# A change to a kernel

A Trainium2 kernel in Tile. Each change is traced through the code before it is run; then its result is given, and at the end why.

## The inputs

From the reference program:

~~~python
D_MODEL = 1024
BATCH = 1
SEQ = 256
DEPTH = 2
GRID_W = 64
CTX_LEN = 256
NORM_EPS = 1e-6
N_MOD = 6
D_RNN = 1024
LRU_HEADS = 16
LRU_BW = D_RNN // LRU_HEADS
LRU_C = 8.0
CONV_W = 4
CONV_LEFT = 2
RET_HEADS = 8
RET_DK = 64
RET_DV = 128
RET_CHUNK = 128
ATT_HEADS = 16
ATT_KV_HEADS = 4
ATT_HD = 64
ATT_WIN = 128
ATT_BLOCK = 128
ROPE_BASE = 10000.0
N_GROUPS = 4
EXPERTS_PER_GROUP = 8
N_EXPERTS = N_GROUPS * EXPERTS_PER_GROUP
TOP_K = 2
D_EXPERT = 512
MOE_BLOCK = 128
N_BRANCHES = 3
IN_SPLITS = (D_RNN, D_RNN, RET_HEADS * RET_DK, RET_HEADS * RET_DK, RET_HEADS * RET_DV,
             RET_HEADS * RET_DV, ATT_HEADS * ATT_HD, ATT_KV_HEADS * ATT_HD, ATT_KV_HEADS * ATT_HD,
             N_BRANCHES * D_MODEL)
D_IN = sum(IN_SPLITS)
CTX_STATE_PARTS = (0, 3, 4, 7, 8)
kernel_name = 'hybrid_lru_retention_swa_hmoe_dit'
~~~

The reference program's inputs, by name, type and shape:

~~~text
x: float32 [1, 256, 1024]
c: float32 [1, 1024]
ctx: float32 [1, 256, 1024]
c_ctx: float32 [1024]
w_mod: float32 [2, 1024, 6144]
b_mod: float32 [2, 6144]
norm1_g: float32 [2, 1024]
norm2_g: float32 [2, 1024]
w_in: float32 [2, 1024, 9728]
lru_conv_w: float32 [2, 4, 1024]
lru_conv_b: float32 [2, 1024]
lru_wa: float32 [2, 2, 16, 64, 64]
lru_ba: float32 [2, 2, 1024]
lru_wx: float32 [2, 2, 16, 64, 64]
lru_bx: float32 [2, 2, 1024]
lru_lambda: float32 [2, 2, 1024]
ret_lambda: float32 [2, 2, 8]
attn_sink: float32 [2, 16]
w_branch_a: float32 [2, 1024, 1024]
w_branch_b: float32 [2, 1024, 1024]
w_branch_c: float32 [2, 1024, 1024]
w_out: float32 [2, 1024, 1024]
router_group_w: float32 [2, 1024, 4]
router_group_b: float32 [2, 4]
router_expert_w: float32 [2, 1024, 32]
router_expert_b: float32 [2, 32]
expert_w_gate: float32 [2, 32, 1024, 512]
expert_w_up: float32 [2, 32, 1024, 512]
expert_w_down: float32 [2, 32, 512, 1024]
final_norm_g: float32 [1024]
~~~

## The kernel

This version passes the check below. Parts that the changes do not touch are left out, as marked.

~~~python
import collections
import math
from contextlib import ExitStack
import numpy as np
import concourse.bass as bass
import concourse.tile as tile
from concourse import mybir
from concourse._compat import with_exitstack
F32 = mybir.dt.float32
F32R = mybir.dt.float32r
I32 = mybir.dt.int32
AF = mybir.ActivationFunctionType
ALU = mybir.AluOpType
AX = mybir.AxisListType
P = 128
D = 1024
KT = D // P
SEG = 256
# ... lines 19 to 23 left out
NE = 32
DE = 512
CAP = 64
# ... lines 27 to 30 left out
def _const_table():
    f32 = np.float32
    cols, at = [], {}
    def put(name, a):
        a = np.asarray(a, f32).reshape(P, -1)
        at[name] = (sum(c.shape[1] for c in cols), a.shape[1])
# ... lines 37 to 43 left out
    base = np.where((dd < 32)[:, None], row[None, :], col[None, :]).astype(f32)
# ... lines 45 to 66 left out
    put("io", np.broadcast_to(np.arange(1, CAP + 1)[None, :], (P, CAP)))
    put("ip", (p % CAP + 1)[:, None])
    return np.ascontiguousarray(np.concatenate(cols, axis=1)), at
@with_exitstack
def body(ctx: ExitStack, tc: tile.TileContext, A, cst, at, out):
    nc = tc.nc
    sb = ctx.enter_context(tc.tile_pool(name="sb", bufs=1))
    psp = ctx.enter_context(tc.tile_pool(name="psp", bufs=8, space=bass.MemoryType.PSUM))
    BUFS = {"uT": 4, "yhl": 4, "y32": 2, "mg": 2, "raw": 2, "ws": 6, "dc": 1, "t4": 7, "t2": 11, "da": 1}
    SIZE = {"uT": 2048, "yhl": 2048, "y32": 2048, "mg": 2048, "raw": 2048, "ws": 1024, "dc": 2048, "t4": 1024,
            "t2": 512, "da": 640}
    cnt = [0]
    def T(tag, shape, dt=F32, name=None):
        cnt[0] += 1
        n = int(np.prod(shape[1:]))
        if tag in BUFS:
            assert n <= SIZE[tag], (tag, shape)
            return sb.tile(list(shape), dt, tag=tag, bufs=BUFS[tag], name=f"{name or tag}_{cnt[0]}",
                           padded_shape=[P, *shape[1:]] if shape[0] != P else None)
        return sb.tile(list(shape), dt, tag=tag, name=f"{name or tag}_{cnt[0]}")
    def S(shape, dt=F32, name="sm", bufs=2):
        cnt[0] += 1
        return sb.tile(list(shape), dt, tag=name, bufs=bufs, name=f"{name}_{cnt[0]}")
    def PS(shape, name="ps"):
        cnt[0] += 1
        return psp.tile(list(shape), F32, tag="ps", bufs=8, name=f"{name}_{cnt[0]}")
# ... lines 93 to 123 left out
    hd = tc.dram_tile([SEG, D], F32, name="h_dram")
    hx = tc.dram_tile([2 * SEG, D], F32, name="h_mid_dram")
    def src_rows(L, t):
        if L == 0:
            return A["ctx"][0, t * P:(t + 1) * P] if t < 2 else A["x"][0, (t - 2) * P:(t - 1) * P]
        return hd[(t - 2) * P:(t - 1) * P]
    class Dense:
        def __init__(self, seq):
            self.seq, self.at, self.raws, self.parts, self.held = seq, 0, {}, {}, 0
        def halves(self, i, kh):
            self.load(i)
            raw = self.raws[i][:, 4 * kh:4 * kh + 4]
            hi = T("ws", [P, 4, 256], F32R, name="whi")
            lo = T("ws", [P, 4, 256], F32R, name="wlo")
# ... lines 138 to 144 left out
        def load(self, upto):
            for i in range(len(self.raws), min(upto + 1, len(self.seq))):
                w2d, c0 = self.seq[i]
                self.raws[i] = T("raw", [P, 8, 256])
                nc.sync.dma_start(self.raws[i], w2d[:, c0:c0 + 256].rearrange("(k p) n -> p k n", p=P))
# ... lines 150 to 153 left out
        def ahead(self):
            self.load(self.at + 1)
            self.split(self.at)
        def step(self):
# ... lines 158 to 160 left out
            self.load(i + 2)
            self.split(i + 1)
            return self.parts[i]
        def T(self, x, n0, n1):
            xhi, xlo = x
            his, los = self.step()
            ps = [PS([P, n1 - n0], "pT") for _ in range(2)]
            for kh in range(2):
                for j in range(2):
                    for k in range(4):
                        kk = 4 * kh + k
                        wh, wl = his[kh][:, k, j * P:(j + 1) * P], los[kh][:, k, j * P:(j + 1) * P]
                        pe.matmul(ps[j], wh, xhi(kk)[:, n0:n1], start=kk == 0, stop=False)
                        pe.matmul(ps[j], wh, xlo(kk)[:, n0:n1], start=False, stop=False)
                        pe.matmul(ps[j], wl, xhi(kk)[:, n0:n1], start=False, stop=kk == 7)
                    tick()
            return ps
        def first(self, x):
            xhi, xlo = x
            self.load(1)
            ps = [[PS([P, 512], "pT") for _ in range(2)] for _ in range(2)]
            for kh in range(2):
# ... lines 183 to 185 left out
                for c in range(2):
                    hi = T("ws", [P, 4, 256], F32R, name="whi")
                    lo = T("ws", [P, 4, 256], F32R, name="wlo")
# ... lines 189 to 191 left out
                if kh:
                    self.at = 2
                    self.parts = {0: None, 1: None}
                    self.load(3)
# ... lines 196 to 208 left out
        def N(self, x, t0, t1):
# ... lines 210 to 212 left out
            for b in range(t0 // 2, t1 // 2):
# ... lines 214 to 225 left out
    def dense_list(L):
        w, seq = A["w_in"][L], []
# ... lines 228 to 232 left out
        def br(x, nm):
            return [s for dc in range(4) for s in ((w, C_GATE + D * x + 256 * dc), (A[nm][L], 256 * dc))]
# ... lines 235 to 239 left out
        return seq + [(A["w_out"][L], 256 * n) for n in range(4)]
# ... lines 241 to 244 left out
    nc.sync.dma_start(craw[:, 0], A["c"].rearrange("b (p k) -> p (b k)", k=8))
    nc.sync.dma_start(craw[:, 1], A["c_ctx"].rearrange("(p k) -> p k", k=8))
# ... lines 247 to 250 left out
    hs = {}
    for t in range(4):
        hs[t] = T("t4", [P, D], name="h0")
        nc.sync.dma_start(hs[t], src_rows(0, t))
    def load_mod0(i, half, kq, tag):
        w = T(tag, [P, 4, 512], name="wmod")
        nc.sync.dma_start(w, A["w_mod"][0, :, i * D + 512 * half:i * D + 512 * half + 512]
                          .rearrange("(p k) n -> p k n", k=8)[:, 4 * kq:4 * kq + 4])
        return w
    def load_mod(L, i, kq, tag):
        w = T(tag, [P, 2, D], name="wmod")
        nc.sync.dma_start(w, A["w_mod"][L, :, i * D:(i + 1) * D]
                          .rearrange("(p k) n -> p k n", k=8)[:, 2 * kq:2 * kq + 2])
        return w
    def load_bias(L, i):
        bt = T("t2", [P, SEG], name="bmod")
        pool.memset(bt, 0.0)
        for m in range(2):
            src = A["b_mod"][L, i * D:(i + 1) * D]
# ... lines 270 to 276 left out
    rows, lam_all = [T("t2", [96, P], name="rows") for _ in range(DEPTH)], T("t2", [P, 64], name="lam")
    sinkb = sb.tile([P, 32], F32, tag="sinkb", name="sinkb")
    def load_small(n):
        if n == 2:
            for dst, nm in ((lam_all[:, 32:64], "ret_lambda"), (sinkb, "attn_sink")):
                nc.sync.dma_start(dst, bass.AP(tensor=A[nm].tensor, offset=A[nm].offset, ap=[[0, P], [1, 32]]))
            return
        L = 0 if n < 2 else 1
        for o, nr, nm in (((0, 8, "norm1_g"), (8, 32, "lru_conv_w"), (40, 8, "lru_conv_b")) if n == 0 else
# ... lines 286 to 288 left out
            src = A[nm][L] if len(A[nm].shape) == 2 else A[nm][L].rearrange("j d -> (j d)")
            nc.sync.dma_start(rows[L][o:o + nr, :], src.rearrange("(r c) -> r c", c=P))
    for n, tag in enumerate(["yhl"] * 4 + ["y32"] * 2 + ["mg"] * 2):
        half, i, kq = n // 4, 1 - n // 2 % 2, n % 2
        wmod[i, half, kq] = load_mod0(i, half, kq, tag)
# ... lines 294 to 297 left out
        if n in (3, 5):
            dns[0].load(n // 2 - 1)
    vec = []
    def vectors(L):
        ps = PS([P, 96])
# ... lines 303 to 340 left out
    mod_d = [[tc.dram_tile([2, D], F32, name=f"modd{L}_{i}") for i in range(6)] for L in range(DEPTH)]
    modT = [[None] * 6 for _ in range(DEPTH)]
    def mod_vec(L, i):
        ps = PS([P, SEG], "psmod")
        bt = None
        for kh in range(2):
            ws = [load_mod(L, i, 2 * kh + n, "mg") for n in range(2)]
# ... lines 348 to 350 left out
            for k in range(4):
                for g in range(4):
                    tc.keep_in_program_order(
                        pe.matmul(ps[32 * g:32 * g + 32], sT[:, 4 * kh + k], ws[k // 2][:, k % 2, g * SEG:(g + 1) * SEG],
# ... lines 355 to 371 left out
    def mod_half(half):
        pss = [PS([P, P], "psmod") for _ in range(2)]
        for i in (1, 0):
            for kq in range(2):
                w = wmod.pop((i, half, kq))
                for k in range(4):
                    for g in range(4):
                        pe.matmul(pss[i][32 * g:32 * g + 32], sT[:, 4 * kq + k], w[:, k, g * P:(g + 1) * P],
                                  start=kq + k == 0, stop=kq == 1 and k == 3, tile_position=(0, 32 * g))
# ... lines 381 to 389 left out
    def bcast(dst, dram_row):
        nc.sync.dma_start(dst, bass.AP(tensor=dram_row.tensor, offset=dram_row.offset, ap=[[0, P], [1, D]]))
    soon, pend, fills, ticks, rate = collections.deque(), collections.deque(), [iter(())], [0], [1.0]
    def tick():
# ... lines 394 to 396 left out
        for _ in range(int(ticks[0] * rate[0]) - int((ticks[0] - 1) * rate[0])):
# ... lines 398 to 406 left out
    def staged(units, step):
# ... lines 408 to 411 left out
        return [[f for _, _, f in sorted(rows[n], key=lambda r: r[:2])] for n in range(min(rows), max(rows) + 1)]
# ... lines 413 to 418 left out
    def rope_T(ps, scale, n0, kind, name, then=None, dst=None):
        x = T("t2", [P, 512], name=name) if dst is None else dst
        act.activation(x[:, n0:], ps, AF.Copy, scale=scale)
        def rest():
            pr = PS([P, SEG], "prot")
            pe.matmul(pr, C("rot" + kind), x[:, SEG:], start=True, stop=True)
            tmp = T("t2", [P, SEG], name="rtmp")
            dve.tensor_mul(tmp, pr, C("sin" + kind))
            dve.tensor_mul(x[:, SEG:], x[:, SEG:], C("cos" + kind))
            dve.tensor_add(x[:, SEG:], x[:, SEG:], tmp)
# ... lines 429 to 432 left out
    def rms_scale(x, junk):
# ... lines 434 to 436 left out
        rsqrt(rs, ss, 1.0 / D, 1)
        return rs
    def norm1(L, hs):
        xs = {}
        xt = [T("uT", [P, 2, D], name="xn") for _ in range(2)]
        rs = {}
        xs = {t: xt[t // 2][:, t % 2] for t in range(4)}
        if L:
            s4, r4 = S([P, 4, 2], name="n1s", bufs=1), S([P, 4, 1], name="n1r", bufs=1)
            for n in range(2):
                cc = slice(512 * n, 512 * n + 512)
                for t in range(4):
                    act.activation(xs[t][:, cc], hs[t][:, cc], AF.Square, accum_out=s4[:, t, n:n + 1])
            for b in range(2):
                sl = slice(2 * b, 2 * b + 2)
                dve.tensor_reduce(r4[:, sl], s4[:, sl], axis=AX.X, op=ALU.add)
                rsqrt(r4[:, sl], r4[:, sl], 1.0 / D, 2)
            for t in range(4):
                tc.keep_in_program_order(dve.tensor_scalar(xs[t], hs[t], r4[:, t], None, op0=ALU.mult))
        for t in range(0 if L else 5):
            if t < 4:
                rs[t] = rms_scale(hs[t], xs[t])
            if t:
                if t % 2:
                    act.activation(xs[t - 1], hs[t - 1], AF.Copy, scale=rs[t - 1])
                else:
                    dve.tensor_scalar(xs[t - 1], hs[t - 1], rs[t - 1], None, op0=ALU.mult)
        hi, lo = [], []
        for _ in range(2):
            hi.append(T("uT", [P, 4, 512], F32R, name="uhi"))
            lo.append(T("uT", [P, 4, 512], F32R, name="ulo"))
        us, early = {}, modT[L][0] is None
        pss = [PS([P, 4, P], "psu") for _ in range(8)]
# ... lines 470 to 506 left out
    def load_lru_w(L, c):
# ... lines 508 to 512 left out
        for di in range(2):
            for ty, nm in enumerate(("lru_wa", "lru_wx")):
                for par in range(2):
                    nc.sync.dma_start(
                        wb[64 * par:64 * par + 64, :, 2 * di + ty, 64 * par:64 * par + 64],
                        A[nm][L, di, 4 * c + par:4 * c + 4:2].rearrange("k i j -> i k j"))
    def lru(L, dn, u, q0, between):
        vt = vec[L]
        y = [T("y32", [P, 4, 512], name="ya") for _ in range(2)]
# ... lines 522 to 525 left out
    def lru_block(L, dn, x, q0, vt, y, c):
        px, py = dn.first(x) if dn.at == 0 and q0 == 0 else (dn.T(x, 0, 512), None)
# ... lines 528 to 563 left out
        py = py or dn.T(x, q0, 512)
# ... lines 565 to 577 left out
        def scan(kk):
            Tt, Q, G = st["T"], st["Q"], st["G"]
            k, hs = 2 * c + kk, []
            for di in range(2):
# ... lines 582 to 592 left out
                hs.append(h)
            dve.tensor_add(hs[0][:, q0:], hs[0][:, q0:], hs[1][:, q0:])
            dve.scalar_tensor_tensor(y[k // 4][:, k % 4, q0:], hs[0][:, q0:], 0.25, ges[kk], op0=ALU.mult, op1=ALU.mult)
# ... lines 596 to 601 left out
    def retention(L, dn, x, q0):
        t0 = q0 // P
        s0 = q0 // SEG
        nt = 4 - t0
        z, mf, mb = C("z"), C("mf"), C("mb")
        st, H = {}, [{} for _ in range(8)]
# ... lines 608 to 641 left out
        def value(h, ts):
# ... lines 643 to 645 left out
            for t in ts:
                ops = [(d["sA"][:, jt, (t - t0) * P:(t - t0 + 1) * P], jt) for jt in range(2)]
# ... lines 648 to 651 left out
        def norm(h):
# ... lines 653 to 656 left out
            for t in range(t0, 4):
                dve.bn_stats(st6[:, t], py[:, t])
                dve.bn_aggr(mv[:, t], st6[:, t])
            rsqrt(rs[:, t0:], mv[:, t0:, 1:2], 1.0, nt)
            sgh = d["sg"][:, :, hh * P:(hh + 1) * P]
            yc = T("t2", [P, 4, P], name="ryc")
            dve.tensor_sub(yc[:, t0:], py[:, t0:], mv[:, t0:, 0:1].to_broadcast([P, nt, P]))
            dve.tensor_mul(sgh, sgh, rs[:, t0:].to_broadcast([P, nt, P]))
            dve.tensor_mul(sgh, sgh, yc[:, t0:])
        def put(h):
            d, hh = H[h], h % 2
            if "y" not in st:
                st["y"] = [T("y32", [P, 4, 512], name="yb") for _ in range(2)]
            pt = PS([P, 4, P], "pryT")
            for t in range(t0, 4):
                pe.transpose(pt[:, t], d["sg"][:, t - t0, hh * P:(hh + 1) * P], ident)
            act.activation(st["y"][h // 4][:, h % 4, q0:], pt[:, t0:].rearrange("p t n -> p (t n)"), AF.Copy, scale=0.5)
# ... lines 674 to 679 left out
        def keys(c):
            pk = dn.T(x, 0, 512)
            kt = T("t4", [P, 2, 512], name="rk2") if L else [T("t2", [P, 512], name="rk") for _ in range(2)]
# ... lines 683 to 692 left out
        def gates(pr):
            sg = T("t2", [P, 2, 256], name="rg") if L else T("t4", [P, 4, 256], name="rg")
            for b, ps in enumerate(dn.N(x, t0, 4)):
# ... lines 696 to 714 left out
    def attention(L, dn, x, q0):
        t0 = q0 // P
        pk = dn.T(x, 0, 512)
        ks, ys, Q = [], {}, [None] * 4
        def stack(kr, i):
# ... lines 720 to 722 left out
            else:
                kk = [T("t4", [P, 2, 512], F32R, name="ak2") for _ in range(2)]
# ... lines 725 to 734 left out
        for b, ps in enumerate(dn.N(x, 0, 4)):
# ... lines 736 to 783 left out
        def put(G, g, s):
            if "y" not in ys:
                ys["y"] = [T("y32", [P, 4, 512], name="yc") for _ in range(2)]
# ... lines 787 to 800 left out
        for g in range(4):
            for s in range(q0 // SEG, 2):
                G = {}
                for hg in range(4):
                    ds = [{} for _ in range(1 if s == 0 else 2)]
                    def val(G=G, ds=ds, g=g, hg=hg, s=s):
                        value(G, [[ds[0]["pT"][:, 2 * i + kt] for kt in range(2)] for i in range(2)] if s == 0
                              else [[d["pT"][:, kt] for kt in range(4)] for d in ds], g, hg)
                    for i, d in enumerate(ds):
                        more = []
                        if i == len(ds) - 1:
# ... lines 812 to 862 left out
    def out_proj(L, dn, mm, q0, ex):
        t0 = q0 // P
        m2 = T("mg", [P, 2, D], name="mod2")
        for m in range(2 if L == 0 else 1):
            bcast(m2[:, m], mod_d[L][2][m])
        a2 = T("mg", [P, 2, D], name="a2")
        g2 = T("t4", [P, D], name="g2")
        bcast(g2, A["norm2_g"][L])
# ... lines 871 to 873 left out
        hs, vs, ss = {}, {}, S([P, 4, 4], name="vss", bufs=1)
        for t in range(t0, 4):
            hs[t] = T("t4", [P, D], name="h")
            nc.sync.dma_start(hs[t], src_rows(L, t))
        if L == 0:
            v01 = T("uT", [P, 2, D], name="v01")
            vs = {t: v01[:, t] for t in range(2)}
        vs.update((t, T("t4", [P, D], name="v")) for t in (2, 3))
        for nch in range(4):
            ps = dn.N(mm, t0, 4)
            if nch < 2:
                ex.load((7 if nch else 3) if L else (5 if nch else 1))
            for b in range(t0 // 2, 2):
                for i in range(2):
                    t = 2 * b + i
                    tmp = T("t2", [P, 256], name="otmp")
                    cc = slice(256 * nch, 256 * nch + 256)
                    dve.scalar_tensor_tensor(tmp, ps[b - t0 // 2][:, i], 0.5, m2[:, 1 - b, cc], op0=ALU.mult, op1=ALU.mult)
                    dve.tensor_add(hs[t][:, cc], hs[t][:, cc], tmp)
                    q = slice(32 * nch, 32 * nch + 32)
                    dve.tensor_mul(by_block(vs[t])[:, q], hs[t][:, cc].rearrange("p (q k) -> p q k", k=8),
                                   a2[:, 1 - b, cc].rearrange("p (q k) -> p q k", k=8))
                    act.activation(tmp, hs[t][:, cc], AF.Square, accum_out=ss[:, t, nch:nch + 1])
        return hs, vs, ss
    def onehot(R, qd, NTL):
        OH = T("ws", [P, NTL, 4, CAP], F32R, name="OH")
        dve.tensor_tensor(OH, C("io")[:, None, None, :].to_broadcast([P, NTL, 4, CAP]),
                          R[:, :, 4 * qd:4 * qd + 4].unsqueeze(3).to_broadcast([P, NTL, 4, CAP]), op=ALU.is_equal)
        return OH
    def norm2_router(L, vs, ss, q0, ex):
        t0 = q0 // P
        NTL = 4 - t0
        s2, s2n = T("raw", [P, 2, D], name="s2"), T("raw", [P, 2, D], name="s2n")
# ... lines 907 to 909 left out
        da = T("da", [P, 288 + NTL * NE], name="rt")
# ... lines 911 to 913 left out
        nc.sync.dma_start(wr[:, :, 0:4], A["router_group_w"][L].rearrange("(p k) n -> p k n", p=P))
        nc.sync.dma_start(wr[:, :, 4:36], A["router_expert_w"][L].rearrange("(p k) n -> p k n", p=P))
        br = S([P, 36], name="br", bufs=1)
        for o, n, nm in ((0, 4, "router_group_b"), (4, 32, "router_expert_b")):
            s = A[nm][L]
            nc.sync.dma_start(br[:, o:o + n], bass.AP(tensor=s.tensor, offset=s.offset, ap=[[0, P], [1, n]]))
        ex.load(10 if L else 8)
        vh = [T("uT", [P, 2, D], F32R, name="vhi") for _ in range(NTL // 2)]
        vl = [T("uT", [P, 2, D], F32R, name="vlo") for _ in range(NTL // 2)]
        lg = T("t2", [P, NTL, 36], name="lg")
        def part(tl, eng):
            hi, lo, v = vh[tl // 2][:, tl % 2], vl[tl // 2][:, tl % 2], vs[t0 + tl]
# ... lines 926 to 928 left out
        for b in range(t0 // 2, 2):
            sl = slice(2 * b, 2 * b + 2)
            dve.tensor_reduce(rs[:, sl], ss[:, sl], axis=AX.X, op=ALU.add)
            rsqrt(rs[:, sl], rs[:, sl], 1.0 / D, 2)
# ... lines 933 to 935 left out
        for b in range(NTL // 2):
            vT = {}
            for tl in (2 * b, 2 * b + 1):
                for kh in range(2):
                    ps = PS([P, 4, P], "pvT")
                    for k in range(4):
                        kk = 4 * kh + k
                        pe.transpose(ps[:, k], vs[t0 + tl][:, kk * P:(kk + 1) * P], ident)
                    vT[tl, kh] = T("t2", [P, 4, P], name="vT")
                    (dve.tensor_copy if kh and t0 + tl > 1 else act.copy)(vT[tl, kh], ps)
            for tl in (2 * b, 2 * b + 1):
                for k in range(8):
                    pe.matmul(pl[:, tl], vT[tl, k // 4][:, k % 4], wr[:, k], start=k == 0, stop=k == 7)
        for tl in range(NTL - 2):
            part(tl, dve)
# ... lines 951 to 995 left out
        for tl in range(NTL):
            pe.transpose(pt[:, tl], R[:, tl], ident)
# ... lines 998 to 1023 left out
        dve.tensor_scalar(nb, ct, float(CAP), None, op0=ALU.is_gt)
        for m in range(2, NTL * P // CAP):
            dve.tensor_scalar(tm, ct, float(CAP * m), None, op0=ALU.is_gt)
# ... lines 1027 to 1031 left out
        dve.tensor_scalar(bs, bs, float(CAP), float(-CAP), op0=ALU.mult, op1=ALU.add)
        ov = t3(NE, "ov", 1)
        dve.tensor_scalar(ov, R, float(CAP), None, op0=ALU.is_gt)
# ... lines 1035 to 1044 left out
        ni = S([1, 1], I32, name="ni", bufs=1)
        dve.tensor_copy(ni, en[0:1, NE - 1:NE])
        return dict(OH=OH, vh=vh, vl=vl, R=R, RT=RT, W2=W2, V12=V12, w12=w12, en=en, ni=ni, NTL=NTL, t0=t0)
    class Experts:
        def __init__(self, L, slots):
            self.L, self.slots, self.tiles = L, slots, []
# ... lines 1051 to 1058 left out
            self.tags, ring = [], collections.deque(slots)
# ... lines 1060 to 1064 left out
        def load(self, n):
            for i in range(len(self.tiles), min(n, len(self.seq))):
                e, kind, kh = self.seq[i]
                src = A["expert_w_" + kind][self.L, e].rearrange("(p k) n -> p k n", p=P)
                tag, ks = self.tags[i], []
                nt = 2 if tag in ("ws", "t4") else 1
                per = src.shape[1] // 2 // nt
                for t in range(nt):
                    w = T(tag, [P, per, src.shape[2]], name="we")
                    k0 = per * (nt * kh + t)
                    nc.sync.dma_start(w, src[:, k0:k0 + per])
                    ks += [w[:, k] for k in range(per)]
                self.tiles.append(ks)
        def get(self, e0, kind):
            i = self.seq.index((e0, kind, 0))
            self.load(i + 4)
            return [self.tiles[i + g] + self.tiles[i + 2 + g] for g in range(2)]
    def swiglu(pg, pu, wsl, n):
        th = T("t2", [P, DE], name="mth")
        act.activation(th[:n], pg[:n], AF.Tanh, scale=0.5)
        dve.scalar_tensor_tensor(th[:n], th[:n], 1.0, pg[:n], op0=ALU.add, op1=ALU.mult)
        hh = T("t2", [P, DE], name="mh")
# ... lines 1087 to 1089 left out
    def moe(L, r, ex, hs):
        NTL, t0 = r["NTL"], r["t0"]
        vh, vl, R, RT, W2 = r["vh"], r["vl"], r["R"], r["RT"], r["W2"]
        acc, NP = [], NE // 2
        keep = tc.keep_in_program_order
        def mm(*a, **k):
            keep(pe.matmul(*a, **k))
        if L:
            m5 = [T("t4", [P, D], name="mod5") for _ in range(NTL // 2)]
            for m in range(NTL // 2):
                bcast(m5[m], mod_d[L][5][m])
        else:
            for t in range(4):
                nc.sync.dma_start(hx[t * P:(t + 1) * P], hs[t])
        ex.load(len(ex.slots))
        OHs, xTs, sels, sl, hTs, ys = {}, {}, {}, {}, {}, {}
        def select(p):
            sels[p] = T("t2", [NE, 2, CAP], F32R, name="sel")
            dve.tensor_copy(sels[p], ident[:NE, 2 * p:2 * p + 2].unsqueeze(2).to_broadcast([NE, 2, CAP]))
        def gather(qd, kh):
            if kh == 0:
                OHs[qd] = r["OH"] if qd == 0 else onehot(R, qd, NTL)
                xTs[qd] = []
            OHf = OHs[qd].rearrange("p t e s -> p t (e s)")
            xT = T("ws", [P, 4, 256], name="xT")
            xTs[qd].append(xT)
            for kp in (2 * kh, 2 * kh + 1):
                ps = PS([P, 2, 256], "pxT")
                for i in range(2):
                    k = 2 * kp + i
                    n = 0
                    for tl in range(NTL):
                        for vv in (vh, vl):
                            mm(ps[:, i], vv[tl // 2][:, tl % 2, k * P:(k + 1) * P], OHf[:, tl],
                                      start=n == 0, stop=n == 2 * NTL - 1)
                            n += 1
                (act.copy if kp % 2 else dve.tensor_copy)(xT[:, 2 * (kp % 2):2 * (kp % 2) + 2], ps)
        def slots(p):
            e0, pi, OHf = 2 * p, p % 2, OHs[p // 2].rearrange("p t e s -> p t (e s)")
            pw = PS([P, 2, 2], "pwsl")
            for tl in range(NTL):
                mm(pw.rearrange("p e i -> p (e i)"), OHf[:, tl, pi * P:(pi + 1) * P],
                          W2[:, tl, e0:e0 + 2].rearrange("p e i -> p (e i)"), start=tl == 0, stop=tl == NTL - 1)
            wsl = S([P, 1], name="wsl", bufs=2)
            for g in range(2):
                dve.tensor_reduce(wsl[64 * g:64 * g + 64], pw[64 * g:64 * g + 64, g], axis=AX.X, op=ALU.add)
            prb = PS([P, NTL * P], "prb")
            mm(prb, sels.pop(p).rearrange("e g s -> e (g s)"), RT.rearrange("e t n -> e (t n)"),
                      start=True, stop=True)
            OHT = T("t2", [P, NTL * P], F32R, name="OHT")
            dve.tensor_scalar(OHT, prb, C("ip"), None, op0=ALU.is_equal)
            sl[p] = wsl, OHT
        def into(p):
            xT, pgu = xTs[p // 2], []
            for kind in ("gate", "up"):
                wts = ex.get(2 * p, kind)
                ps = PS([P, DE], "p" + kind)
                for k in range(8):
                    if p == 0 and kind == "gate" and k == 4:
                        gather(0, 1)
                    for g in range(2):
                        o = p % 2 * P + 64 * g
                        mm(ps[64 * g:64 * g + 64], xT[k // 4][:, k % 4, o:o + 64],
                                  wts[g][k], start=k == 0, stop=k == 7, tile_position=(0, 64 * g))
                pgu.append(ps)
            if p == 0:
                slots(0)
            hTs[p] = swiglu(*pgu, sl[p][0], P)
        def flip(p):
            pt = PS([P, 4, P], "phT")
            for f in range(4):
                keep(pe.transpose(pt[:, f], hTs[p][:, f * P:(f + 1) * P], ident))
            hTs[p] = T("t2", [P, 4, P], name="hT")
            act.copy(hTs[p], pt)
        def down(p):
            wts, hT = ex.get(2 * p, "down"), hTs.pop(p)
            yh, yl = T("t4", [P, D], F32R, name="myh"), T("t4", [P, D], F32R, name="myl")
            ys[p] = yh, yl
            for half in range(2):
                cc = slice(512 * half, 512 * half + 512)
                pd = PS([P, 512], "pdn")
                for f in range(4):
                    for g in range(2):
                        mm(pd[64 * g:64 * g + 64], hT[:, f, 64 * g:64 * g + 64], wts[g][f][:, cc],
                                  start=f == 0, stop=f == 3, tile_position=(0, 64 * g))
                rows_out(yh[:, cc], yl[:, cc], pd, cc, P)
        def rows_out(yh, yl, pd, cc, n):
            y = pd
            if L:
                y = T("t2", [n, 512], name="my")
                dve.tensor_mul(y, pd, m5[0][:n, cc])
            act.copy(yh, y)
            dve.tensor_sub(yl, y, yh.bitcast(F32))
        def combine(p):
            (yh, yl), OHT = ys.pop(p), sl.pop(p)[1]
            last = p >= NP - 2 and not L
            if p == NP - 2 and not L:
                for tl in range(NTL):
                    a, h = acc[tl // 2][:, tl % 2], hs[t0 + tl]
                    dve.tensor_mul(a, a, m5[1 if t0 + tl < 2 else 0])
                    dve.tensor_add(h, h, a)
            if not acc and not L:
                acc.extend(T("mg", [P, 2, D], name="acc") for _ in range(NTL // 2))
            for half in range(2):
                cc = slice(512 * half, 512 * half + 512)
                for tl in range(NTL):
                    ps = PS([P, 512], "pcb")
                    mm(ps, OHT[:, tl * P:(tl + 1) * P], yh[:, cc], start=True, stop=False)
                    mm(ps, OHT[:, tl * P:(tl + 1) * P], yl[:, cc], start=False, stop=True)
                    if L:
                        h = hs[t0 + tl][:, cc]
                        dve.tensor_add(h, h, ps)
                        continue
                    dst = acc[tl // 2][:, tl % 2, cc]
                    if last:
                        h = hs[t0 + tl][:, cc]
                        dve.tensor_mul(dst, ps, m5[1 if t0 + tl < 2 else 0][:, cc])
                        (pool if tl < NTL // 2 else dve).tensor_add(h, h, dst)
                    elif p == 0:
                        dve.tensor_copy(dst, ps)
                    else:
# ... lines 1211 to 1218 stand in the diff
            if p == NP - 2 and L == 0:
                m5 = [T("ws", [P, D], name="mod5") for _ in range(NTL // 2)]
                for m in range(NTL // 2):
                    bcast(m5[m], mod_d[L][5][m])
                for t in range(4):
                    hs[t] = T("t4", [P, D], name="h")
# ... lines 1225 to 1258 stand in the diff
            e1 = S([P, 1], name="e1f", bufs=1)
            dve.tensor_reduce(e1, ef, axis=AX.X, op=ALU.add)
            ei = S([1, 1], I32, name="ei", bufs=1)
            dve.tensor_scalar(ei, e1[0:1], float(NE - 1), None, op0=ALU.min)
            ev = nc.sync.value_load(ei[0:1, 0:1], min_val=0, max_val=NE - 1)
            vb = S([P, NTL, 2], name="vb", bufs=1)
            dve.tensor_scalar(vb, V12, base, None, op0=ALU.subtract)
            oh = [T("t2", [P, NTL, CAP], name="xoh") for _ in range(2)]
            for i in range(2):
                dve.tensor_tensor(oh[i], C("io")[:, None, :].to_broadcast([P, NTL, CAP]),
                                  vb[:, :, i:i + 1].to_broadcast([P, NTL, CAP]), op=ALU.is_equal)
            pw = PS([CAP, 2], "xpw")
            for i in range(2):
                for tl in range(NTL):
                    pe.matmul(pw[:, 0:1], oh[i][:, tl], w12[:, tl, i:i + 1], start=i + tl == 0,
                              stop=i == 1 and tl == NTL - 1)
            wsl = S([CAP, 1], name="xwsl", bufs=1)
            dve.tensor_scalar(wsl, pw[:, 0:1], 0.5, None, op0=ALU.mult)
            dve.tensor_add(oh[0], oh[0], oh[1])
            ohr = T("t2", [P, NTL, CAP], F32R, name="xohr")
            dve.tensor_copy(ohr, oh[0])
            pt = PS([CAP, NTL, P], "xpt")
            for tl in range(NTL):
                pe.transpose(pt[:, tl], oh[0][:, tl], ident)
            OHT = T("t2", [CAP, NTL, P], F32R, name="xOHT")
            dve.tensor_copy(OHT, pt)
            xT = T("t2", [P, 8, CAP], name="xxT")
            px = PS([P, 8, CAP], "xpx")
            for k in range(8):
                n = 0
                for tl in range(NTL):
                    for vv in (vh, vl):
                        pe.matmul(px[:, k], vv[tl // 2][:, tl % 2, k * P:(k + 1) * P], ohr[:, tl],
                                  start=n == 0, stop=n == 2 * NTL - 1)
                        n += 1
            dve.tensor_copy(xT, px)
            pgu = {}
            for kind in ("gate", "up"):
                ps = PS([CAP, DE], "xp" + kind)
                for kq in range(4):
                    w = T("ws", [P, 2, DE], name="xw")
                    nc.sync.dma_start(w, A["expert_w_" + kind][L, bass.ds(ev, 1)]
                                      .rearrange("a (p k) n -> p (a k) n", p=P)[:, 2 * kq:2 * kq + 2])
                    for k in range(2):
                        pe.matmul(ps, xT[:, 2 * kq + k], w[:, k], start=kq + k == 0, stop=kq == 3 and k == 1)
                pgu[kind] = ps
            hh = swiglu(pgu["gate"], pgu["up"], wsl, CAP)
            pt = PS([P, 4, CAP], "xphT")
            for f in range(4):
# ... lines 1308 to 1323 stand in the diff
                    cc = slice(512 * half, 512 * half + 512)
                    ps = PS([P, 512], "xpc")
                    pe.matmul(ps, OHT[:, tl], yh[:, cc], start=True, stop=False)
                    pe.matmul(ps, OHT[:, tl], yl[:, cc], start=False, stop=True)
                    dst = dsts[tl][:, cc]
                    dve.tensor_add(dst, dst, ps)
            dve.tensor_scalar(base, base, float(CAP), None, op0=ALU.add)
    def mod_steps():
        for L, i in [(0, 2), (0, 4), (0, 3), (0, 5)] + [(1, i) for i in range(6)]:
            yield from mod_vec(L, i)
    fills[0] = mod_steps()
    for L in range(DEPTH):
        q0 = 0 if L == 0 else SEG
        dn = dns[L]
        if L == 0:
            load_lru_w(0, 0)
        u = norm1(L, hs)
        if not L:
            load_mask()
        load_tables()
        early, late = retention(L, dn, u, q0)
        ya = lru(L, dn, u, q0, early)
        ya, steps = split_y(ya, q0)
        push(steps[:3])
        yb = late(steps[3:])
        for _ in fills[0]:
            pass
        mg = [T("mg", [P, 4, 512], name="mg") for _ in range(2)]
        for dc in range(4):
            product(0, dc, dn, ya, gate(dn, u, q0), q0, mg)
        drain()
        yb, steps = split_y(yb["y"], q0)
        push(steps)
        yc, query = attention(L, dn, u, q0)
        rate[0] = 1.15 if L == 0 else 0.9
        query(0)
        query(1)
        for dc in range(4):
            product(1, dc, dn, yb, gate(dn, u, q0), q0, mg)
            if dc < 2:
                query(dc + 2)
        rate[0] = 1.0
        drain()
        yc, steps = split_y(yc["y"], q0)
        push(steps)
        mm, steps = split_y(mg, q0, ("y32", "uT"))
        for dc in range(4):
            ths = gate(dn, u, q0)
            drain()
            product(2, dc, dn, yc, ths, q0, mg)
            if dc:
                push(steps[:2] if dc == 1 else steps[dc:dc + 1])
        drain()
        if L == 0:
            ex = Experts(L, ["dc"] + ["yhl"] * 4 + ["y32"] * 2 + ["ws*", "raw", "mg*", "mg*", "raw", "t4+", "t4+"])
        else:
            ex = Experts(L, ["uT"] * 2 + ["dc"] + ["yhl"] * 4 + ["y32"] * 2 + ["ws*"] + ["raw"] * 2 + ["mg", "mg", "t4+"])
        hs, vs, ss = out_proj(L, dn, mm, q0, ex)
        r = norm2_router(L, vs, ss, q0, ex)
        fg = moe(L, r, ex, hs)
        if L == 0:
            for t in (2, 3):
                nc.sync.dma_start(src_rows(1, t), hs[t])
            dns[1].load(1)
    halves, fs = [slice(512 * n, 512 * n + 512) for n in range(2)], S([P, 2, 2], name="fss", bufs=1)
    for n, cc in enumerate(halves):
        for t in (2, 3):
            junk = T("t2", [P, 512], name="junk")
            act.activation(junk, hs[t][:, cc], AF.Square, accum_out=fs[:, t - 2, n:n + 1])
    for t in (2, 3):
        rs, rt = S([P, 1], name="ss", bufs=4), S([P, 1], name="rs", bufs=4)
        dve.tensor_reduce(rs, fs[:, t - 2], axis=AX.X, op=ALU.add)
        rsqrt(rt, rs, 1.0 / D, 1)
        for cc in halves:
            dve.scalar_tensor_tensor(hs[t][:, cc], hs[t][:, cc], rt, fg[:, cc], op0=ALU.mult, op1=ALU.mult)
            nc.sync.dma_start(out[0, (t - 2) * P:(t - 1) * P, cc], hs[t][:, cc])
_INS = ['x', 'c', 'ctx', 'c_ctx', 'w_mod', 'b_mod', 'norm1_g', 'norm2_g', 'w_in', 'lru_conv_w', 'lru_conv_b',
        'lru_wa', 'lru_ba', 'lru_wx', 'lru_bx', 'lru_lambda', 'ret_lambda', 'attn_sink', 'w_branch_a',
        'w_branch_b', 'w_branch_c', 'w_out', 'router_group_w', 'router_group_b', 'router_expert_w',
        'router_expert_b', 'expert_w_gate', 'expert_w_up', 'expert_w_down', 'final_norm_g']
def kernel(**inputs):
# ... lines 1405 to 1415 left out
    table, at = _const_table()
    arrays["in_const_dram"] = table
    cst = nc.dram_tensor("in_const_dram", table.shape, _mybir.dt.from_np(table.dtype), kind="ExternalInput").ap()
    out = nc.dram_tensor("out_0_dram", (1, SEG, D), F32, kind="ExternalOutput").ap()
# ... lines 1420 to 1423 left out
~~~

## The check

Each version is built for the chip and then run in the instruction-level simulator with its race detector on. The run must end, and the outputs must be finite and agree with the reference within bounds. A version can fail by a data race, a semaphore race, a deadlock, NaN or inf, wrong values, a read of memory that it has not written, or a refusal by the build. The simulator fills memory that was never written with NaN and refuses most reads of bytes that still belong to an earlier tile. Tile gives a tile its slot at its first write; tiles of one tag take their slots in the order in which the code first writes them, while other ready work may be reordered; a deadlock over slots is found when the kernel is built.

## Change 1, to the kernel above

~~~diff
--- before.py
+++ after.py
@@ -1211,8 +1211,10 @@
                         dve.tensor_add(dst, dst, ps)
         gather(0, 0)
         select(0)
-        fg = None
+        fg = nblk = None
         for p in range(NP):
+            if p == NP // 2 - 2:
+                nblk = nc.values_load(r["ni"][0:1, 0:1], min_val=0, max_val=NTL * P * 2 // CAP)
             if p == NP - 1 and L:
                 fg = T("t4", [P, D], name="fg")
                 bcast(fg, A["final_norm_g"])
@@ -1225,34 +1227,31 @@
                     nc.sync.dma_start(hs[t], hx[t * P:(t + 1) * P])
             if p == NP // 2:
                 down(p - 1)
+                ex.load(12 * p + sum(t[-1] != "*" for t in ex.slots))
                 combine(p - 1)
-                ex.load(12 * p + 4)
-                moe_rest(L, r, [hs[t0 + tl] if L else acc[tl // 2][:, tl % 2] for tl in range(NTL)], rows_out)
-                gather(p // 2, 0)
                 gather(p // 2, 1)
-                select(p)
-                slots(p)
-            if p + 1 < NP and p + 1 != NP // 2:
+                moe_rest(L, r, nblk, [hs[t0 + tl] if L else acc[tl // 2][:, tl % 2] for tl in range(NTL)], rows_out)
+            if p + 1 < NP:
                 select(p + 1)
             into(p)
             if p % (NP // 2):
                 down(p - 1)
             flip(p)
-            if p + 1 < NP and p + 1 != NP // 2:
+            if p + 1 < NP:
                 if p % 2:
                     gather((p + 1) // 2, 0)
-                    gather((p + 1) // 2, 1)
+                    if p + 1 != NP // 2:
+                        gather((p + 1) // 2, 1)
                 slots(p + 1)
             if p % (NP // 2):
                 combine(p - 1)
         down(NP - 1)
         combine(NP - 1)
         return fg
-    def moe_rest(L, r, dsts, rows_out):
+    def moe_rest(L, r, nblk, dsts, rows_out):
         NTL, vh, vl, V12, w12 = r["NTL"], r["vh"], r["vl"], r["V12"], r["w12"]
         base = S([P, 1], name="base", bufs=1)
         dve.memset(base, 0.0)
-        nblk = nc.values_load(r["ni"][0:1, 0:1], min_val=0, max_val=NTL * P * 2 // CAP)
         with tc.For_i(0, nblk, 1):
             ef = S([P, NE], name="ef", bufs=1)
             dve.tensor_scalar(ef, r["en"], float(CAP), base, op0=ALU.mult, op1=ALU.is_le)
@@ -1308,16 +1307,16 @@
                 pe.transpose(pt[:, f], hh[:CAP, f * P:(f + 1) * P], ident[:CAP, :CAP])
             hT = T("t2", [P, 4, CAP], name="xhT")
             act.copy(hT, pt)
-            wd = [T("ws", [P, D], name="xwd") for _ in range(4)]
-            for f in range(4):
-                nc.sync.dma_start(wd[f], A["expert_w_down"][L, bass.ds(ev, 1)]
-                                  .rearrange("a (p k) n -> p (a k) n", p=P)[:, f])
             yh, yl = T("t4", [CAP, D], F32R, name="xyh"), T("t4", [CAP, D], F32R, name="xyl")
             for half in range(2):
                 cc = slice(512 * half, 512 * half + 512)
                 ps = PS([CAP, 512], "xpd")
-                for f in range(4):
-                    pe.matmul(ps, hT[:, f], wd[f][:, cc], start=f == 0, stop=f == 3)
+                for fh in range(2):
+                    wd = T("ws", [P, 2, 512], name="xwd")
+                    nc.sync.dma_start(wd, A["expert_w_down"][L, bass.ds(ev, 1)]
+                                      .rearrange("a (p k) n -> p (a k) n", p=P)[:, 2 * fh:2 * fh + 2, cc])
+                    for f in (2 * fh, 2 * fh + 1):
+                        pe.matmul(ps, hT[:, f], wd[:, f % 2], start=f == 0, stop=f == 3)
                 rows_out(yh[:, cc], yl[:, cc], ps, cc, CAP)
             for tl in range(NTL):
                 for half in range(2):
~~~

### Trace

1. The hunks, in order.
- Hunk 1: `nc.values_load` of `r["ni"]` moves to p = NP//2 − 2 = 6; `nblk` becomes an argument.
- Hunk 2a, p = 8: `ex.load(12*p + 4)` becomes `ex.load(12*p + sum(...))` and moves before `combine(7)`. Tags dc, yhl, y32, raw, mg, uT, t4.
- Hunk 2b: `select(8)`, `gather(4, 0)`, `slots(8)` move to p = 7, and `gather(4, 1)` moves just before `moe_rest`. Tags ws (OH, xT), t2 (sel, OHT), `wsl`, ps.
- Hunk 3: `moe_rest` loses its `values_load`.
- Hunk 4: four `wd` tiles [P, 1024] become one `wd` [P, 2, 512] per (half, fh), tag ws.

2. The moved load of `nblk`. `ni` is written by `dve.tensor_copy(ni, en[0:1, NE - 1:NE])` in `norm2_router`, before `moe` starts. Its tag has bufs=1, and the next write is in layer 1's router, after this read. The bound is unchanged: 16 for L=0, 8 for L=1. The value now lives in registers over p = 6, 7 and into the loop. Nothing printed rewrites it.

3. Hunk 4, values. The source view is `(p k) n -> p k n` with 512 rows, so k = 4. Slice `[:, 2fh:2fh+2, cc]` has shape [128, 2, 512] and matches `wd`; 1024 elements meets `SIZE["ws"]`. For half 0: fh=0 uses f=0,1 with `wd[:,0]`, `wd[:,1]` = k 0,1; fh=1 uses f=2,3 = k 2,3. `start` is set at f=0 and `stop` at f=3, all on one `xpd` tile of 512 columns, one bank. The products equal the old `wd[f][:, cc]`. Each `wd` is read by two matmuls that need only `hT` and that tile, so one free ws slot is enough, where four were needed before.

4. Emission order around the loop, by hand.
- p=7: `select(8)`, `into(7)`, `down(6)`, `flip(7)`, `gather(4,0)`, `slots(8)`, `combine(6)`.
- p=8: `down(7)`, `ex.load`, `combine(7)`, `gather(4,1)`, loop, `select(9)`, `into(8)`; 8 % 8 = 0 skips `down`; `flip(8)`, `slots(9)`; no `combine`.
- p=9: `down(8)`, `gather(5,0)`, `gather(5,1)`, `slots(10)`, `combine(8)`.
- p=15: no select or gather; the tail calls `down(15)`, `combine(15)`.
Is anything read before it is made? `slots(8)` pops `sels[8]` and reads `OHs[4]`, both made earlier in p=7. `into(8)` reads `xTs[4][0]` and `[1]`, both written before the loop. `sl` holds keys 6, 7, 8 separately and each `combine` pops its own. `dsts` still follow `combine(7)`.

5. `wsl` has bufs=2. `wsl` of 7 is read in `swiglu` in `into(7)`. `wsl` of 8 is written at the end of p=7 into the slot of 6, whose reader `into(6)` is earlier. It crosses the loop and is read in `into(8)`; the loop uses the separate tag `xwsl`. The same two-deep pattern is satisfied at every p.

6. Tag ws, 6 slots, across the loop. Which tiles have readers after it? OH4 is read by `slots(9)`; both xT4 tiles by `into(8)` and `into(9)`. That is three held, three free. xT3 ends at `into(7)` and OH3 at `slots(7)`. Inside the loop, `xw` tiles are each read by two matmuls and released; `wd` likewise by step 3. Three slots carry that rotation. With the old four simultaneous `wd` tiles, 3 + 4 = 7 would have exceeded 6; hunk 4 removes that. At p=7 the peak is xT3 twice and OH4, three.

7. The prefetch count. For L=0 the slots list has 14 entries; "ws*", "mg*", "mg*" end in a star, so the sum is 11 and the call is `ex.load(107)`. For L=1 there are 15 entries, one starred, so the sum is 14 and the call is `ex.load(110)`. Twelve entries per pair gives 96 entries for pairs 0 to 7, all read by `down(7)` or earlier. Entries 96 to 106 (or 109) now cross the loop, where four did. The lines that build `self.tags` from the ring (1060 to 1064) are left out, so which tag each entry gets cannot be read from the page. The count equals the number of unstarred slots, so it can fit if starred entries leave the ring after first use; `acc` taking both mg slots in L=0 agrees with "mg*".

8. Could the prefetch starve an unshared tag? dc has 1 slot, yhl 4, y32 2, raw 2, uT 4. In L=0 the list uses 1, 4, 2, 2 of these. In L=1 it takes two uT, and `vh`, `vl` take NTL//2 = 1 each, total 4; mg has 2 entries and no `acc`, since `acc` is made only when `not L`. The loop allocates none of these tags, and earlier occupants are released by `down(7)`, emitted before the load.

9. Tag t4, 7 slots, is shared with the loop's `xyh`, `xyl`. An expert entry on t4 takes nt = 2 tiles.
- L=0: two "t4+" entries are at most 4 tiles. `hs` was sent to `hx` and is reloaded at p=14. With `xyh`, `xyl` that makes 6. Before the loop, `myh`, `myl` of 7 make 6 as well; those of 6 are released by `combine(6)`, already emitted.
- L=1: `hs[2]`, `hs[3]`, one `m5`, one entry of 2 tiles make 5; `xyh`, `xyl` make 7, exactly full. Before the loop, `myh`, `myl` of 7 fill the same two slots and `combine(7)` releases them. If the entry's DMA had to wait for a slot, it would follow `down(7)` in tag order, and `combine(7)` needs no t4 slot or DMA, so no cycle forms.

10. Tag t2, 11 slots. New across the loop: OHT of 8; `sel` of 8 is consumed in `slots(8)`. Inside: `oh` twice, `ohr`, `xOHT`, `xxT`, `mth`, `mh`, `xhT`, `my`. `oh` ends at the transposes, `ohr` at the gather matmuls, `xxT` after the up matmuls. The peak is about five plus one. Persistent t2 tiles from left-out router lines are not countable, but one extra tile against 11 leaves room beside the steady state of p=7.

11. PSUM and races. `pxT`, `pwsl` and `prb` are evacuated by instructions emitted before the loop, so no ps tile crosses it. Each has its own tile. All accesses go through pool tiles, with no manual semaphore added or removed. Accumulation groups in `gather` and `slots` keep their `start` flags.

12. Weighing. No printed line gives a wrong value, an unwritten read or a slot count above its limit. The riskiest new access is the enlarged prefetch crossing the loop, with t4 at 7 of 7 in L=1, and ws at three held; `wd = T("ws", [P, 2, 512])` inside the fh loop closes the latter. A slot deadlock at build is the remaining possibility, resting on left-out ring lines. The forecast is a pass.

Verdict before the run: it passes the check (chance of passing: 73 in 100).

### Result

The version deadlocked.

~~~text
DeadlockException: Deadlock detected!
Tile base_3483_18397 (needed by I-18398, InstMemset from kernel.py::1254) is waiting for a slot of tag 'base' of pool 'sb' (bufs=1); all of that tag's slots are held by base_1724_9528.
Tile dca_2099_11242 (needed by I-11243, InstDMACopy from kernel.py::102) is waiting for a slot of tag 'da' of pool 'sb' (bufs=1); all of that tag's slots are held by rt_1313_7710.
Tile xw_1739_9652 (needed by I-9530, BassTileLoopBlock from kernel.py::1255) is waiting for a slot of tag 'ws' of pool 'sb' (bufs=6); only 3 of that tag's slots are held (by OH_1676_9318, xT_1677_9320, xT_1721_9491), but this control-flow block can't start until as many are free as its body uses.
Tile we_1780_9816 (needed by I-9817, InstDMACopy from kernel.py::1075) is waiting for a slot of tag 'y32' of pool 'sb' (bufs=2); all of that tag's slots are held by we_1700_9433, we_1701_9435.
Tile we_1783_9837 (needed by I-9838, InstDMACopy from kernel.py::1075) is waiting for a slot of tag 'raw' of pool 'sb' (bufs=2); all of that tag's slots are held by we_1702_9437, we_1703_9439.
Tile we_1792_9871 (needed by I-9872, InstDMACopy from kernel.py::1075) is waiting for a slot of tag 'dc' of pool 'sb' (bufs=1); all of that tag's slots are held by we_1708_9449.
Tile we_1793_9873 (needed by I-9874, InstDMACopy from kernel.py::1075) is waiting for a slot of tag 'yhl' of pool 'sb' (bufs=4); all of that tag's slots are held by we_1709_9451, we_1710_9453, we_1711_9455, we_1712_9457.
If the tiles on a line above must be live at the same time, raise bufs= for their tag or give some of them another tag.
  line 1419, in kernel: with _tile.TileContext(nc) as tc:
~~~

## Trying a fix

The `ws` line gives the fault: the loop block I-9530 waits with three of six slots held, by OH_1676, xT_1677 and xT_1721. These are `OHs[4]` and both halves of `xTs[4]`, whose readers `slots(9)`, `into(8)` and `into(9)` follow the loop. Moving the gathers and `select(8)` before `moe_rest` set this off. The block needs its body's whole slot use free at entry. The body writes eight `xw` and four `xwd` tiles, twelve in all, likely spread over more than three slots. Step 6 counted only what progress needs. The `base`, `da`, `y32`, `raw`, `dc` and `yhl` lines name later tiles, stuck behind the block. A repair can cap the body at three `ws` tiles; reusing three tiles does so in both layers and keeps the gathers early.

~~~diff
--- before.py
+++ after.py
@@ -1292,9 +1292,10 @@
                         n += 1
             dve.tensor_copy(xT, px)
-            pgu = {}
+            pgu, xw = {}, collections.deque(T("ws", [P, 2, DE], name="xw") for _ in range(3))
             for kind in ("gate", "up"):
                 ps = PS([CAP, DE], "xp" + kind)
                 for kq in range(4):
-                    w = T("ws", [P, 2, DE], name="xw")
+                    xw.rotate(-1)
+                    w = xw[0]
                     nc.sync.dma_start(w, A["expert_w_" + kind][L, bass.ds(ev, 1)]
                                       .rearrange("a (p k) n -> p (a k) n", p=P)[:, 2 * kq:2 * kq + 2])
@@ -1313,5 +1314,6 @@
                 ps = PS([CAP, 512], "xpd")
                 for fh in range(2):
-                    wd = T("ws", [P, 2, 512], name="xwd")
+                    xw.rotate(-1)
+                    wd = xw[0]
                     nc.sync.dma_start(wd, A["expert_w_down"][L, bass.ds(ev, 1)]
                                       .rearrange("a (p k) n -> p (a k) n", p=P)[:, 2 * fh:2 * fh + 2, cc])
~~~

The body now creates three `ws` tiles, so three held plus three used is six. All twelve loads have shape [P, 2, 512]; each reload of a tile is ordered by Tile after the two matmuls that read it, so values stay the same. The block may next lack slots of another tag: `t2`, with OHT of 8 held, or `t4`, counted at seven of seven in layer 1. The left-out lines keep that risk open, but a pass is more likely. Chance of passing: 80 in 100.

The patched version deadlocked.

~~~text
DeadlockException: Deadlock detected!
Tile xoh_3479_18419 (needed by I-18390, BassTileLoopBlock from kernel.py::1255) is waiting for a slot of tag 't2' of pool 'sb' (bufs=11); only 2 of that tag's slots are held (by OHT_3437_18267, RT_3140_17056), but this control-flow block can't start until as many are free as its body uses.
Tile we_3520_18632 (needed by I-18633, InstDMACopy from kernel.py::1075) is waiting for a slot of tag 'mg' of pool 'sb' (bufs=2); all of that tag's slots are held by we_3452_18321, we_3453_18323.
Tile we_3527_18662 (needed by I-18663, InstDMACopy from kernel.py::1075) is waiting for a slot of tag 'uT' of pool 'sb' (bufs=4); all of that tag's slots are held by vhi_3107_16950, vlo_3108_16951, we_3456_18329, we_3457_18331.
[cut]
~~~

### A second try, on top of the first

The first fault is gone: the layer 0 loop no longer stops the build, and no `ws` line is printed. A second fault of the same kind, which the first one hid, now shows on `t2`. The message is cut. Its first line has two of 11 slots held, by OHT_3437 and RT_3140, so nine are free. The body writes two `oh`, then `ohr`, `OHT`, `xT`, `th`, `hh` and `hT`: eight. In layer 1 `rows_out` adds one `my` per half: ten. Two plus ten is twelve. The change caused this by moving `slots(8)` before the loop, which holds its OHT. Step 10 counted only a live peak. The repair must save one slot; both `oh` tiles, each at most 256 columns, fit one tile of 512.

~~~diff
--- before.py
+++ after.py
@@ -1263,5 +1263,6 @@
             vb = S([P, NTL, 2], name="vb", bufs=1)
             dve.tensor_scalar(vb, V12, base, None, op0=ALU.subtract)
-            oh = [T("t2", [P, NTL, CAP], name="xoh") for _ in range(2)]
+            oh2 = T("t2", [P, 2, NTL, CAP], name="xoh")
+            oh = [oh2[:, i] for i in range(2)]
             for i in range(2):
                 dve.tensor_tensor(oh[i], C("io")[:, None, :].to_broadcast([P, NTL, CAP]),
~~~

The body now writes nine `t2` tiles in layer 1 and seven in layer 0, so two held plus nine is exactly 11. The packed tile has 2*4*64 = 512 columns in layer 0, the limit of `SIZE`. Its halves are disjoint slices, so values stay. The nearest other risk is `t4` in layer 1: `hs` twice, `m5`, one entry of two tiles, `xyh` and `xyl` make seven of seven. That fits, so a pass is likely. Chance of passing: 85 in 100.

The patched version passed the check.

The run confirms that both patches together pass the check; the patched version was not run on a chip. For the check they cure the fault: the early gathers and the prefetch stay, and the body asks for fewer slots. The loop gives up slot room, since its twelve weight loads share three tiles and the two `oh` halves are released together. `ws` has no slot to spare in either layer, and layer 1 has none in `t2` or, by the forecast's count, `t4`. The `t2` patch was not run alone. The second try's count of `t2` tiles takes it that the left-out lines 1087 to 1089 of `swiglu` write none; the refusal and the pass both fit that count. The first try also names `select(8)` as a cause of the `ws` fault, but its `sel` is a `t2` tile that `slots(8)` uses up before the loop.

## Why change 1 failed

The deciding rule comes from the messages: a `For_i` block starts only when, in every tag, as many slots are free as its body allocates tiles (apart from the cap named next), whatever the body's live peak. Before the change the body had as many `ws` tiles and passed, so the demand is likely capped at `bufs`. What protected it was order: both gathers, whose three `ws` tiles are now held at entry, and `slots(8)`, whose OHT takes a `t2` slot, came after `moe_rest`. The second run shows the same rule on `t2`, for layer 1.

On a chip. The build stops while the instructions are being ordered, so no program exists and nothing reaches a chip.

The trace in hindsight. Step 6 found the place and counted the three held tiles correctly, then closed wrongly: "Three slots carry that rotation." It assumed, unchecked, that a dynamic loop body takes and releases slots one at a time, as unrolled code does. The body writes 12 `ws` tiles before hunk 4 and 12 after, so that hunk did not lower the demand.

Step 3's "one free ws slot is enough" and step 12's claim that `wd = T("ws", [P, 2, 512])` closes the risk fall with it, as does step 6's "hunk 4 removes that". Step 12's "No printed line gives" a slot count above its limit is false too. It placed the remaining deadlock risk in left-out ring lines, while the deciding `T("ws", ...)` calls and gathers are printed.

Step 10 used the same peak count, "about five plus one", and concluded that there was room, although `RT` was held as well and the body of layer 1 writes ten `t2` tiles by the second try's count. The second run refused exactly that tag in layer 1.

Step 7's 107 and 110 recount correctly. Step 9's `t4` worry concerns lines that the patched version keeps, and it passed.

To carry over. When a change makes tiles live across a `tc.For_i` block, count for each tag of those tiles the tiles the body allocates, not their peak liveness, and check that this count plus the tiles held across the loop fits in `bufs`. A body that allocates more `ws` tiles than the free `ws` slots passed here only when the moved `ws` tiles were not held at entry.
